# A change to a kernel

A Trainium2 kernel in Tile. Each change is traced through the code before it is run; then its result is given, and at the end why.

## The inputs

From the reference program:

~~~python
D_MODEL = 1024
BATCH = 1
SEQ = 256
DEPTH = 2
HEAD_DIM = 64
ROPE_THETA = 10000.0
SWA_HEADS = 16
SWA_KV_HEADS = 4
SWA_WINDOW = 128
SWA_BLOCK = 128
SWA_Q = SWA_HEADS * HEAD_DIM
SWA_KV = SWA_KV_HEADS * HEAD_DIM
SWA_IN = SWA_Q + 2 * SWA_KV
NSA_HEADS = 16
NSA_KV_HEADS = 4
CMP_LEN = 32
CMP_STRIDE = 16
CMP_HIDDEN = 256
SEL_BLOCK = 64
SEL_TOPN = 16
NSA_WINDOW = 512
NSA_QCHUNK = 32
SEL_FORCE = 1e4
NSA_Q = NSA_HEADS * HEAD_DIM
NSA_KV = NSA_KV_HEADS * HEAD_DIM
NSA_IN = NSA_Q + 6 * NSA_KV + 3 * NSA_HEADS
D_FF = 3584
N_EXPERTS = 8
TOP_K = 2
DN_ALPHA = (2 * DEPTH) ** 0.25
DN_BETA = (8 * DEPTH) ** -0.25
LN_EPS = 1e-5
NEG_INF = -1e30
N_EVEN = (DEPTH + 1) // 2
N_ODD = DEPTH // 2
kernel_name = 'hybrid_swa_sink_nsa_moe_deepnorm'
~~~

The reference program's inputs, by name, type and shape:

~~~text
x: float32 [1, 256, 1024]
a_w_in: float32 [1, 1024, 1536]
a_w_out: float32 [1, 1024, 1024]
a_sinks: float32 [1, 16]
b_w_in: float32 [1, 1024, 2608]
b_w_out: float32 [1, 1024, 1024]
b_cmp_pos_k: float32 [1, 32, 64]
b_cmp_pos_v: float32 [1, 32, 64]
b_cmp_k_w1: float32 [1, 2048, 256]
b_cmp_k_w2: float32 [1, 256, 64]
b_cmp_v_w1: float32 [1, 2048, 256]
b_cmp_v_w2: float32 [1, 256, 64]
ffn_w_gate: float32 [1, 1024, 3584]
ffn_w_up: float32 [1, 1024, 3584]
ffn_w_down: float32 [1, 3584, 1024]
moe_router: float32 [1, 1024, 8]
moe_w_gate: float32 [1, 8, 1024, 3584]
moe_w_up: float32 [1, 8, 1024, 3584]
moe_w_down: float32 [1, 8, 3584, 1024]
ln_gain: float32 [2, 2, 1024]
ln_bias: float32 [2, 2, 1024]
~~~

## The kernel

This version passes the check below. Parts that the changes do not touch are left out, as marked.

~~~python
from contextlib import ExitStack
import numpy as np
import concourse.bass as bass
import concourse.tile as tile
from concourse import mybir
from concourse._compat import with_exitstack
F32 = mybir.dt.float32
F32R = mybir.dt.float32r
BF16 = mybir.dt.bfloat16
I32 = mybir.dt.int32
U32 = mybir.dt.uint32
AF = mybir.ActivationFunctionType
OP = mybir.AluOpType
AX = mybir.AxisListType
P = 128
S = 256
NT = S // P
D = 1024
KT = D // P
HD = 64
NH = 16
NKV = 4
G = NH // NKV
DFF = 3584
FC = 512
NFC = DFF // FC
NE = 8
CMP_LEN = 32
CMP_STRIDE = 16
NCMP = (S - CMP_LEN) // CMP_STRIDE + 1
CP = 16
CMP_HID = 256
SWA_IN = 1536
NSA_IN = 2608
SCALE = HD ** -0.5
ALPHA = 4 ** 0.25
EPS = 1e-5
NEG = -1e30
# ... lines 39 to 61 stand in the diff
    inv = f32(1.0) / (f32(10000.0) ** (np.arange(0, HD, 2, dtype=f32) / f32(HD)))
    ang = np.arange(S, dtype=f32)[:, None] * inv[None, :].astype(f32)
    cos, sin = np.cos(ang).astype(f32), np.sin(ang).astype(f32)
    rope = np.stack([np.concatenate([cos, cos], 1), np.concatenate([-sin, sin], 1)], 1)
    rope = np.concatenate([rope, rope * f32(SCALE)], 1)
    i, j = np.arange(P)[:, None], np.arange(P)[None, :]
    tri = np.where(j <= i, 0.0, NEG)
    upper = np.where(j > i, 0.0, NEG)
    masks = np.stack([np.concatenate([tri] * 4, 1),
                      np.concatenate([upper, tri] * 2, 1)], 1)
    eye = np.eye(P)
    before = (i < j) * 1.0
    bf = np.concatenate([eye, before, np.ones((P, P)), masks.reshape(P, -1)], 1)
    c = np.arange(CP)[None, :]
    seen = ((CMP_STRIDE * c + CMP_LEN - 1 <= np.arange(S)[:, None]) & (c < NCMP)) * 1.0
    cmp_mask = np.stack([np.where(seen > 0, 0.0, NEG), seen], 1)
    fl = np.concatenate([eye, np.broadcast_to(j + 1, (P, P)), np.broadcast_to(np.arange(NE)[None, :], (P, NE)),
                         np.full((P, 1), -0.5), (i // CP == np.arange(8)[None, :]) * 1.0], 1)
    return {"rope": rope.astype(f32), "cbf": bf.astype(bf16), "cf": fl.astype(f32),
            "cmask": cmp_mask.astype(f32)}
@with_exitstack
def trunk(ctx: ExitStack, tc: tile.TileContext, a, out, dbg=None):
    nc = tc.nc
    dbg = dbg or {}
    PE, ACT, DVE, POOL, SP = nc.tensor, nc.scalar, nc.vector, nc.gpsimd, nc.sync
    const = ctx.enter_context(tc.tile_pool(name="const", bufs=1))
    act = ctx.enter_context(tc.tile_pool(name="act", bufs=1))
    wts = ctx.enter_context(tc.tile_pool(name="wts", bufs=1))
# ... lines 90 to 109 stand in the diff
    def new_raw():
        pool, n = state["more"] or (None, 0)
        if state["there"] < n:
# ... lines 113 to 132 stand in the diff
        if exact:
            n, cols = raw.shape[1:]
            hi, lo = (wts.tile([P, PART], F32R, name=x, tag=x, bufs=LIVE)[:, :n * cols]
# ... lines 136 to 142 stand in the diff
            ready.append((raw,))
        load()
    def feed():
        for _ in feed_steps():
            pass
    def take(count=1, spare=None):
        spare = max(0, LIVE - count) if spare is None else spare
        while (raws or state["loaded"] < len(order)) and len(ready) < count + spare:
# ... lines 151 to 154 left out
    def mm3(ps, lhs, w, first, last):
        (xh, xl), (wh, wl) = lhs, w
        PE.matmul(ps, xh, wh, start=first, stop=False)
        PE.matmul(ps, xh, wl, start=False, stop=False)
        PE.matmul(ps, xl, wh, start=False, stop=last)
    def gemm(ps, T, part, k0, kt, cols=slice(None)):
        wh, wl = part
        for k in range(wh.shape[1]):
            mm3(ps, (T[0][:, k0 + k, :], T[1][:, k0 + k, :]), (wh[:, k, cols], wl[:, k, cols]),
                k0 + k == 0, k0 + k == kt - 1)
    def new_T():
        return tuple(act.tile([P, KT, P], F32R, name=n, tag=n, bufs=2) for n in ("Th", "Tl"))
    def transposed(src):
        T = new_T()
        for h in range(2):
            ps = bank().rearrange("p (k t) -> p k t", k=4)
            for k in range(4):
                PE.transpose(ps[:, k, :], src[:, (4 * h + k) * P:(4 * h + k + 1) * P], ident)
            split(T[0][:, 4 * h:4 * h + 4, :], T[1][:, 4 * h:4 * h + 4, :], ps)
        return T
    class Lazy(dict):
        def __init__(self, make):
            super().__init__()
            self.make = make
        def __missing__(self, t):
            self[t] = self.make(t)
            return self[t]
    def project(Ts, width, outs, whole=0, fine=False):
        def add(t, part, k0):
            for k in range(0, part[0].shape[1], 1 if fine else KT):
                gemm(outs[t], Ts[t], [x[:, k:k + 1] for x in part] if fine else part, k0 + k, KT)
                yield
        outs.update({t: bank()[:, :width] for t in range(NT)})
        k0 = 0
        if whole:
            Ts[0]
            parts = take(whole)
            for t in range(NT):
                for i, part in enumerate(parts):
                    yield from add(t, part, i * KT // whole)
        while not whole and k0 < KT:
            part, = take()
            for t in range(NT):
                yield from add(t, part, k0)
            k0 += part[0].shape[1]
# ... lines 200 to 202 left out
    def after(n, g):
        for _ in range(n):
            yield
        yield from g
    def every(n, g):
        while True:
            for _ in range(n - 1):
                yield
            if next(g, g) is g:
                return
            yield
    def timed(*what):
        for k in range(max(k for k, _ in what) + 1):
            for step, g in what:
                if step == k:
                    next(g, None)
            yield
    def weave(main, *side):
        for _ in main:
            for g in side:
                next(g, None)
        return side
    def together(*gens):
        gens = list(gens)
        while gens:
            gens = [g for g in gens if next(g, gens) is not gens]
    def together_gen(*gens):
        gens = list(gens)
        while gens:
            gens = [g for g in gens if next(g, gens) is not gens]
            yield
    def run(*gens):
        for g in gens:
            yield from g
    class Norm:
        def __init__(self, xs, i, j):
            self.xs = xs
            self.at = i, j
            self.st = [act.tile([P, 2, 6], F32, name="st", bufs=2) for _ in range(NT)]
        def load(self, gain, bias):
            i, j = self.at
            self.gain, self.bias = gain, bias
            for dst, src in ((gain, a["ln_gain"]), (bias, a["ln_bias"])):
                ACT.dma_start(dst, src[i, j:j + 1, :].to_broadcast([P, D]))
        def load_raw(self):
            gb = wts.tile([P, PART], F32, name="raw", tag="raw", bufs=RAW)
            self.load(gb[:, :D], gb[:, D:])
            return self
        def add(self, t, h, ps):
            s = slice(h * 512, (h + 1) * 512)
            DVE.scalar_tensor_tensor(self.xs[t][:, s], self.xs[t][:, s], ALPHA, ps, op0=OP.mult, op1=OP.add)
            self.stats(t, h)
        def stats(self, t, h):
            DVE.bn_stats(self.st[t][:, h, :], self.xs[t][:, h * 512:(h + 1) * 512])
        def moments(self, t):
            mv = act.tile([P, 4], F32, name="mv", bufs=2)
            DVE.bn_aggr(mv[:, 0:2], self.st[t])
# ... lines 260 to 272 stand in the diff
            self.apply(t)
    def out_half(oTs, norm, Ts):
        ps = [bank() for _ in range(NT)]
        parts = take(2, 1)
        for t in range(NT):
            for i, part in enumerate(parts):
                gemm(ps[t], oTs[t], part, i * KT // 2, KT)
            norm.add(t, 1, ps[t])
            norm.close(t, Ts)
    def keep(name, xs):
        if name in dbg:
            for t in range(NT):
                SP.dma_start(dbg[name][t * P:(t + 1) * P, :], xs[t])
    def rotate(pool, ps, t, n, scaled=0):
        A, B = (pool.tile([P, 8, HD], F32, name="rot", tag="pt", bufs=PT)[:, :n, :] for _ in range(2))
        H = HD // 2
        def tab(k, lo, hi):
            return rope[:, t, 2 * scaled + k, lo:hi].unsqueeze(1).to_broadcast([P, n, hi - lo])
        DVE.tensor_tensor(A, ps, tab(0, 0, HD), op=OP.mult)
        DVE.tensor_tensor(B[:, :, :H], ps[:, :, H:], tab(1, 0, H), op=OP.mult)
        DVE.tensor_tensor(B[:, :, H:], ps[:, :, :H], tab(1, H, HD), op=OP.mult)
        DVE.tensor_tensor(A, A, B, op=OP.add)
        return A
    def four_T(src):
        pb = bank().rearrange("p (k t) -> p k t", k=4)
        for g in range(4):
            PE.transpose(pb[:, g, :], src[:, g].rearrange("p a d -> p (a d)"), ident)
        return pb
    def queries(pool, dst, ps, t, gap=1):
        q = rotate(pool, ps.rearrange("p (h d) -> p h d", d=HD), t, 8, 1)
        qs = pool.tile([P, 8, 2, HD], F32R, name="qs", tag="p", bufs=PB)
        split(qs[:, :, 0, :], qs[:, :, 1, :], q)
        for _ in range(gap):
            yield
        for h in (0, 4):
            ACT.activation(dst[:, h:h + 4, :], four_T(qs[:, h:h + 4].bitcast(F32)), AF.Copy)
# ... lines 309 to 317 left out
    def attention(units, done):
        units = list(units)
        n = len(units)
        for i in range(n + LAG + 1):
            for back in (1, LAG, 0, LAG + 1):
                if 0 <= i - back < n:
                    next(units[i - back], None)
                    if back == LAG + 1:
                        done(i - back)
            yield
    def out_first(oTs, norm):
        ps, cur = [], []
        def add(j):
            if j == 0:
                ps.extend(bank() for _ in range(NT))
# ... lines 333 to 335 left out
            for t in range(NT):
                mm3(ps[t], (oTs[t][0][:, j, :], oTs[t][1][:, j, :]), (wh[:, j % 4, :], wl[:, j % 4, :]),
                    j == 0, j == KT - 1)
                if j == KT - 1:
                    norm.add(t, 0, ps[t])
        return add
    def pairs(units, oTs, norm):
        add = out_first(oTs, norm)
        every, ends = [], {}
        for j in range(KT):
            every += units(j)
            ends[len(every) - 1] = j
        def done(i):
            if ends.get(i, 0) > 0:
                add(ends[i] - 1)
# ... lines 351 to 358 stand in the diff
    def plan_swiglu(w):
        back = None
        for wg, wu, wd in w:
            for c in range(NFC):
                f = slice(c * FC, (c + 1) * FC)
                plan(wg[:, f])
                plan(wu[:, f])
                if back is not None:
                    plan(back)
                back = wd[f, :]
        plan(back)
# ... lines 370 to 373 left out
    plan(wb[:, KC:KC + 512])
    plan(wb[:, :512])
    plan(wb[:, KS:KS + 512])
    for w in w1s:
        plan(w, False)
    for c in (KW, KW + 280):
        plan(wb[:, c:c + 280])
    plan(wb[:, 512:1024])
    for h in range(2):
        plan(wo[:, h * 512:(h + 1) * 512])
# ... lines 384 to 398 stand in the diff
        PT, PB = 6, 6
        kT = pool.tile([P, 2, NKV, S], F32R, name="kT")
        v = pool.tile([P, NT, NKV, HD], F32, name="v")
        qT = [pool.tile([P, NH, P], F32R, name=f"qT{t}") for t in range(NT)]
        def keys_values(ps, t):
            ps = ps.rearrange("p (h d) -> p h d", d=HD)
            ts = slice(t * P, (t + 1) * P)
            ACT.activation(v[:, t], ps[:, NKV:, :], AF.Copy)
            yield from keys(pool, kT[:, 0, :, ts], kT[:, 1, :, ts], ps[:, :NKV, :], t)
        def unit(t, j):
# ... lines 409 to 414 left out
            PE.matmul(ps, identb, (mask_band if t else mask_tri)[:, :2 * nk], start=True, stop=False,
                      skip_group_check=True)
            for i in range(2):
                for part in range(2):
                    PE.matmul(s[:, i, :], qT[t][:, 2 * j + i, :], kT[:, part, g, :nk], start=False,
                              stop=i == 1 and part == 1, skip_group_check=True)
            DVE.tensor_reduce(mx[:, 0, :], s, axis=AX.X, op=OP.max, negate=True)
            DVE.tensor_tensor(mx[:, 1, :], mx[:, 0, :], nsink[:, 1, hs], op=OP.min)
# ... lines 423 to 425 left out
            DVE.tensor_tensor(mx[:, 2, :], mx[:, 1, :], nsink[:, 0, hs], op=OP.add)
# ... lines 427 to 429 left out
            for i in range(2):
                DVE.tensor_scalar(p[:, i, :], p[:, i, :], mx[:, 5, i:i + 1], None, op0=OP.mult)
            yield
            pb = bank()[:, :2 * nk]
            for k in range(t + 1):
                for i in range(2):
                    n = 2 * k + i
                    PE.transpose(pb[:, n * P:(n + 1) * P], p[:, i, k * P:(k + 1) * P], ident)
            pt = pool.tile([P, 2 * S], F32, name="pt", tag="pt", bufs=PT)[:, :2 * nk]
            ACT.activation(pt, pb, AF.Copy)
            yield
            po = bank()
            for k in range(t + 1):
                for i in range(2):
                    n = 2 * k + i
                    PE.matmul(po[i * HD:(i + 1) * HD, :P], v[:, k, g, :], pt[:, n * P:(n + 1) * P],
# ... lines 446 to 464 stand in the diff
                for t in range(n):
                    for i, part in enumerate(parts):
                        gemm(ps[t], Ts[t], part, i * KT // 2, KT)
            else:
                for i in range(2):
                    part, = take()
                    for t in range(n):
                        gemm(ps[t], Ts[t], part, i * KT // 2, KT)
        def down(c, hTs, ys, last, between=None):
            def add(t, i, part):
                for k in range(2):
                    for o in range(2):
                        mm3(ys[t][o], (hTs[t][0][:, 2 * i + k, :], hTs[t][1][:, 2 * i + k, :]),
                            (part[0][:, k, o * 512:(o + 1) * 512], part[1][:, k, o * 512:(o + 1) * 512]),
                            c == 0 and i + k == 0, c == NFC - 1 and i + k == 2)
# ... lines 480 to 486 left out
            else:
# ... lines 488 to 490 left out
                for t in range(n):
                    for i, part in enumerate(parts):
                        add(t, i, part)
                    late.append(last(t, ys[t]))
# ... lines 495 to 498 left out
        back, late = None, []
        for job, (Ts, follow, last) in enumerate(jobs):
            ys = None
            for c in range(NFC):
                gs = [bank() for _ in range(n)]
                gate_up(gs, Ts, c == 0)
# ... lines 505 to 511 stand in the diff
                gate_up(us, Ts, False)
# ... lines 513 to 529 stand in the diff
                follow(c)
                back = (lambda between=None, c=c, hTs=hTs, ys=ys, last=last:
# ... lines 532 to 537 stand in the diff
        def add_ffn(t, ys):
# ... lines 539 to 554 stand in the diff
        posT = pool.tile([P, 2, CMP_LEN // 2], F32, name="posT")
        posn = pool.tile([CMP_LEN // 2, 2, P], F32, name="posn", tag="pt", bufs=PT)
        for k, pos in enumerate(("b_cmp_pos_k", "b_cmp_pos_v")):
            ACT.dma_start(posn[:, k, :], a[pos][0].rearrange("(k s) d -> k (s d)", s=2))
        w2 = pool.tile([P, 6, HD], F32, name="w2", tag="pt", bufs=PT)
        wk2, wv2 = w2[:, :4].rearrange("p (k e) d -> p k e d", k=2), w2[:, 4:]
        for e in range(2):
            ACT.dma_start(wk2[:, :, e, :], a["b_cmp_k_w2"][0].rearrange("(k p) d -> p k d", p=P))
        ACT.dma_start(wv2, a["b_cmp_v_w2"][0].rearrange("(k p) d -> p k d", p=P))
        gate = pool.tile([P, NT, NH, 3], F32, name="gate")
        kT = pool.tile([P, 2, NKV, 2, S], F32R, name="kT")
        v = pool.tile([P, NT, 2, NKV, HD], F32, name="v")
        qT = [pool.tile([P, NH, P], F32R, name=f"qT{t}") for t in range(NT)]
        kcc = pool.tile([P, NKV, 2, CP], F32R, name="kcc")
        vcc = pool.tile([P, 2, 4, 2, HD], F32, name="vcc")
        cT = wts.tile([P, 2, NKV, S], F32, name="cT", tag="raw", bufs=RAW)
        def blocks_in(ps, t):
            ps = ps.rearrange("p (h d) -> p h d", d=HD)
            ds = []
            for k in range(2):
                src = rotate(pool, ps[:, :NKV, :], t, NKV) if k == 0 else ps[:, NKV:, :]
                d = pool.tile([P, NKV, 2, HD], F32, name="d", tag="pt", bufs=PT)
                ACT.activation(d, twice(src), AF.Copy)
                ds.append(d)
# ... lines 579 to 581 left out
        def compress():
            C = NKV * CP
# ... lines 584 to 589 left out
            for k in range(2):
                X = Xs[:, k]
                POOL.memset(X[:, CMP_LEN // 4:, :, NCMP:], 0.0)
                for s in range(2):
                    rows = slice(s * HD, (s + 1) * HD)
                    for hf in range(2):
                        n, ls = CP - hf, slice(hf * 8, (hf + 1) * 8)
                        src = cT[rows, k].rearrange("p g (c l) -> p g l c", l=CMP_STRIDE)[:, :, s::2, hf:]
# ... lines 598 to 694 left out
        def unit(t, j, heads):
# ... lines 696 to 733 left out
            for m, (i, br, k) in enumerate(steps):
                h = heads[i]
                PE.matmul(po[h * HD:(h + 1) * HD, :], v[:, k, br, g, :], pt[:, m * P:(m + 1) * P],
                          start=k + br == 0, stop=False, skip_group_check=True)
            if heads[-1] == 1:
                PE.matmul(po, vcc[:, j // 4, j % 4].rearrange("p e d -> p (e d)"), pcT[:, t, j // 4, :], start=False,
                          stop=True, skip_group_check=True)
                split(oTs[t][0][:, j, :], oTs[t][1][:, j, :], po)
        kc, q0, ks, kw, gs, q1 = ({} for _ in range(6))
        for _ in project(Ts, 512, kc, 2):
            pass
        comp = compress()
        together(*weave(project(Ts, 512, q0), run(*(blocks_in(kc[t], t) for t in range(NT)), one(comp))))
        together(*weave(project(Ts, 512, ks),
                        run(one(comp), *(queries(pool, qT[t][:, 0:8, :], q0[t], t) for t in range(NT)))))
        sel = [selected(ks[t], t) for t in range(NT)]
        for g in sel:
            next(g)
        next(comp)
        together(*sel)
        next(comp)
        state["ahead"] = RAW
        together(*weave(project(Ts, 280, kw), one(comp)))
        win = [window(kw[t], t) for t in range(NT)]
        together(*weave(project(Ts, 280, gs, fine=True),
                        timed((0, win[0]), (1, win[1]), (W0, win[0]), (W1, win[1]), (C0, comp), (C1, comp))))
        oTs = Lazy(lambda t: new_T())
        norm = Norm(xs, 1, 0)
        att = pairs(lambda j: [unit(1, j, (0,)), unit(1, j, (1,)), unit(0, j, (0, 1))], oTs, norm)
        cmp0 = compressed(0)
        rest = weave(project(Ts, 512, q1, fine=True),
                     timed((0, cmp0), *((1, window_gates(gs[t], t)) for t in range(NT)), (2, cmp0), (3, cmp0),
                           (CT, cmp0)),
# ... lines 767 to 772 stand in the diff
        norm.load(gb[:, :D], gb[:, D:])
    load_more()
# ... lines 775 to 781 stand in the diff
    asb = moe.tile([P, NT, NE], BF16, name="asb")
    x3p = [moe.tile([P, 3, D], BF16, name=f"x3p{t}") for t in range(NT)]
    zs, yTs, logits = {}, {}, {}
    def centre(t, mv):
        zs[t] = act.tile([P, D], F32, name="z", tag="Th", bufs=2)
        for h in range(2):
            s = slice(h * 512, (h + 1) * 512)
            DVE.tensor_scalar(zs[t][:, s], xs[t][:, s], mv[:, 0:1], mv[:, 3:4], op0=OP.subtract, op1=OP.mult)
    def turn(t):
        yT = yTs[t] = act.tile([P, KT, P], F32, name="yT", tag="Tl", bufs=2)
        for h in range(2):
            ps = bank().rearrange("p (k t) -> p k t", k=4)
            for k in range(4):
                PE.transpose(ps[:, k, :], zs[t][:, (4 * h + k) * P:(4 * h + k + 1) * P], ident)
            for k in range(4):
                i = 4 * h + k
                if t and h:
                    DVE.tensor_scalar(yT[:, i, :], ps[:, k, :], gbT[:, 0, i:i + 1], gbT[:, 1, i:i + 1],
                                      op0=OP.mult, op1=OP.add)
                else:
                    ACT.activation(yT[:, i, :], ps[:, k, :], AF.Identity, scale=gbT[:, 0, i:i + 1],
                                   bias=gbT[:, 1, i:i + 1])
    def router(t):
        logits[t] = bank()[:, :NE]
        for k in range(KT):
            PE.matmul(logits[t], yTs[t][:, k, :], rt[:, k, :], start=k == 0, stop=k == KT - 1)
    def top2(t):
        DVE.max(top[:, t], logits[t])
        DVE.max_index(idx[:, t], top[:, t], logits[t])
        DVE.tensor_tensor(hot[:, t], iota8.unsqueeze(1).to_broadcast([P, 2, NE]),
                          idx[:, t, :2].unsqueeze(2).to_broadcast([P, 2, NE]), op=OP.is_equal)
        DVE.tensor_tensor(asb[:, t], hot[:, t, 0], hot[:, t, 1], op=OP.add)
        DVE.tensor_tensor(asg[:, t], hot[:, t, 0], hot[:, t, 1], op=OP.add)
    def place(t):
        ps = bank()[:, :NE]
        for k in range(t):
            PE.matmul(ps, ones, asb[:, k, :], start=k == 0, stop=False)
        PE.matmul(ps, before, asb[:, t, :], start=t == 0, stop=True)
        DVE.scalar_tensor_tensor(slot[:, t], ps, 1.0, asg[:, t], op0=OP.add, op1=OP.mult)
    def share():
# ... lines 822 to 828 stand in the diff
        DVE.tensor_scalar_add(f, e, 1.0)
# ... lines 830 to 838 stand in the diff
        DVE.tensor_copy(gates[:, :, :, 0], g)
        yield
        DVE.tensor_tensor(rest, g, gates[:, :, :, 0], op=OP.subtract)
        yield
        DVE.tensor_copy(gates[:, :, :, 1], rest)
        yield
        DVE.tensor_tensor(gates[:, :, :, 2], rest, gates[:, :, :, 1], op=OP.subtract)
    def natural(t):
# ... lines 847 to 853 stand in the diff
        if k == 0:
            DVE.tensor_tensor(zs[t][:, s], xs[t][:, s], x3p[t][:, 0, s], op=OP.subtract)
            ACT.activation(x3p[t][:, 1, s], zs[t][:, s], AF.Copy)
        else:
            DVE.tensor_tensor(x3p[t][:, 2, s], zs[t][:, s], x3p[t][:, 1, s], op=OP.subtract)
    class Expert:
        def __init__(self, slot_e, gate_e):
            self.slot, self.gate = slot_e, gate_e
            self.banks = {}
# ... lines 863 to 871 stand in the diff
            def product(ps, h, k, part, t, **how):
                f = slice((4 * h + k) * P, (4 * h + k + 1) * P)
                PE.matmul(ps[:, k * P:(k + 1) * P], x3p[t][:, part, f], pick[:, t, :], **how)
            choose(0)
            if self.banks:
                yield
                for h in range(2):
                    for part in range(3):
                        for k in range(4):
                            product(self.banks[h], h, k, part, 0, start=False, stop=False, skip_group_check=True)
# ... lines 882 to 884 left out
            if self.banks:
                yield
            for h in range(2):
                if self.banks:
                    ps = self.banks[h]
                    for part in range(3):
                        for k in range(4):
                            product(ps, h, k, part, 1, start=False, stop=part == 2, skip_group_check=True)
# ... lines 893 to 898 left out
                split(*(x[:, 4 * h:4 * h + 4, :] for x in self.T), ps.rearrange("p (k s) -> p k s", k=4))
                yield
            if self.banks:
# ... lines 902 to 907 left out
            self.back = moe.tile([P, NT, P], F32R, name="back", bufs=2)
# ... lines 909 to 914 left out
        def combine(self, _, ys):
            yh, yl = (act.tile([P, D], F32R, name=x, tag=x, bufs=2) for x in ("Th", "Tl"))
            for o, y in enumerate(ys):
                s = slice(o * 512, (o + 1) * 512)
                ACT.activation(yh[:, s], y, AF.Identity, scale=self.share)
                DVE.scalar_tensor_tensor(yl[:, s], y, self.share, yh[:, s].bitcast(F32), op0=OP.mult, op1=OP.subtract)
            def add():
                for o in range(2):
                    s = slice(o * 512, (o + 1) * 512)
                    for t in range(NT):
                        ps = bank()
                        PE.matmul(ps, self.back[:, t, :], yh[:, s], start=True, stop=False)
                        PE.matmul(ps, self.back[:, t, :], yl[:, s], start=False, stop=True)
                        DVE.tensor_tensor(acc[t][:, s], acc[t][:, s], ps, op=OP.add)
            return add
    experts = [Expert(lambda t, e=e: slot[:, t, e:e + 1], lambda t, e=e: gates[:, t, e, :])
               for e in range(dbg.get("experts", NE))]
    class Coming:
        def __init__(self, e, steps):
            self.e, self.steps = e, steps
        def __getitem__(self, t):
            next(self.steps, None)
            return self.e.T
        def finish(self):
            for _ in self.steps:
                pass
    coming = [Coming(x, x.gather()) for x in experts]
    ps = [bank() for _ in range(NT)]
    parts = take(2, 1)
    state.update(more=(moe, MORE - 1), ahead=RAW + MORE - 1)
    load()
    for i, part in enumerate(parts):
        gemm(ps[0], oTs[0], part, i * KT // 2, KT)
    with tc.manual_schedule(engines={PE.engine, DVE.engine, POOL.engine, ACT.engine}):
        norm.add(0, 1, ps[0])
# ... lines 950 to 956 stand in the diff
        gemm(ps[1], oTs[1], [x[:, 2:] for x in parts[1]], 6, KT)
        natural(0)
        experts[0].cover()
        router(0)
        norm.add(1, 1, ps[1])
# ... lines 962 to 993 stand in the diff
    if dbg.get("stop") == "x3":
        return
    acc = xs
    ps = bank()
    for t in range(NT):
        PE.matmul(ps[:, :NE], ones, asb[:, t, :], start=t == 0, stop=t == NT - 1)
    most = moe.tile([P, 1], F32, name="most")
    count = moe.tile([P, 1], I32, name="count")
    DVE.tensor_reduce(most, ps[:, :NE], axis=AX.X, op=OP.max)
    DVE.tensor_copy(count, most)
    norm = Norm(xs, 1, 1)
    def job(e):
        def follow(c):
            if e + c == 0:
                for t in range(NT):
                    ACT.activation(acc[t], xs[t], AF.Copy, scale=ALPHA)
# ... lines 1010 to 1021 stand in the diff
            DVE.tensor_scalar_add(slot, slot, -float(CAP))
            with tc.For_i(0, NE, 1) as e:
                own_e = moe.tile([P, NT, 1], F32, name="own_e")
                own_g = moe.tile([P, NT, 1, 3], BF16, name="own_g")
                DVE.tensor_copy(own_e, slot[:, :, bass.ds(e, 1)])
                DVE.tensor_copy(own_g, gates[:, :, bass.ds(e, 1), :])
                x = Expert(lambda t: own_e[:, t, :], lambda t: own_g[:, t, 0, :])
                for _ in x.gather():
                    pass
                del order[:], raws[:], ready[:]
# ... lines 1032 to 1043 stand in the diff
def kernel(**inputs):
    import concourse.bacc as _bacc
    from concourse.bass_utils import run_bass_kernel_spmd as _run
    nc = _bacc.Bacc("TRN2", target_bir_lowering=False, num_devices=1)
    given = {n: np.ascontiguousarray(inputs[n]) for n in _INS}
    given.update(constants())
    arrays, aps = {}, {}
# ... lines 1051 to 1058 left out
~~~

## The check

Each version is built for the chip and then run in the instruction-level simulator with its race detector on. The run must end, and the outputs must be finite and agree with the reference within bounds. A version can fail by a data race, a semaphore race, a deadlock, NaN or inf, wrong values, a read of memory that it has not written, or a refusal by the build. The simulator fills memory that was never written with NaN and refuses most reads of bytes that still belong to an earlier tile. Tile gives a tile its slot at its first write; tiles of one tag take their slots in the order in which the code first writes them, while other ready work may be reordered; a deadlock over slots is found when the kernel is built.

## Change 1, to the kernel above

~~~diff
--- before.py
+++ after.py
@@ -39,23 +39,37 @@
 CAP = 128
 RAW = 7
 LIVE = 3
-MORE = 5
+MORE = 7
 LAG = 3
 NPT = 8
 GRAIN = 8
-AFTER = 2
+AFTER = 0
 EVERY = 3
 COMP1 = 4
-W0 = 9
+W0 = 7
 W1 = 13
 C0 = 6
 C1 = 14
-CT = 9
-D1 = 1
+CT = 11
+D1 = 2
 GAP = 2
 ORD = (0, 1)
 F1 = 4
-F2 = 1
+F2 = 0
+HB = 1
+PKB = 1
+HTB = 1
+F3 = 2
+F4 = 0
+A0 = 1
+GE = 5
+LASTP = 2
+SQ = 3
+SG = 3
+SA = 6
+SE = 5
+SH = 2
+SD = 1
 def constants():
     import ml_dtypes
     f32, bf16 = np.float32, ml_dtypes.bfloat16
@@ -90,20 +104,25 @@
     psum = ctx.enter_context(tc.tile_pool(name="psum", bufs=8, space=bass.MemoryType.PSUM))
     def bank(dtype=F32):
         return psum.tile([P, 512], dtype, name="ps", tag="ps")
-    cbf = const.tile([P, 3 * P + 2 * 512], BF16, name="cbf")
+    cbf = const.tile([P, 3 * P], BF16, name="cbf")
     cf = const.tile([P, 2 * P + NE + 9], F32, name="cf")
-    rope = const.tile([P, NT, 4, HD], F32, name="rope")
-    cmask = const.tile([P, NT, 2, CP], F32, name="cmask")
+    attn = tc.tile_pool(name="attn", bufs=1)
+    passing = attn.__enter__()
+    masks = passing.tile([P, 2 * 512], BF16, name="masks")
+    rope = passing.tile([P, NT, 4, HD], F32, name="rope")
+    cmask = passing.tile([P, NT, 2, CP], F32, name="cmask")
+    nsink = passing.tile([P, 2, NH], F32, name="nsink")
     xs = [act.tile([P, D], F32, name=f"x{t}") for t in range(NT)]
     SP.dma_start(cf[:, :P], a["cf"][:, :P])
-    SP.dma_start(xs[0], a["x"][0, :P, :])
+    for h in range(2):
+        SP.dma_start(xs[0][:, h * 512:(h + 1) * 512], a["x"][0, :P, h * 512:(h + 1) * 512])
     ident, iota1, iota8, mhalf, own = (
         cf[:, :P], cf[:, P:2 * P], cf[:, 2 * P:2 * P + NE], cf[:, 2 * P + NE:2 * P + NE + 1], cf[:, 2 * P + NE + 1:])
     identb, before, ones = cbf[:, :P], cbf[:, P:2 * P], cbf[:, 2 * P:3 * P]
-    mask_tri, mask_band = (cbf[:, 3 * P + 512 * k:3 * P + 512 * (k + 1)] for k in range(2))
-    def split(hi, lo, src, engine=DVE):
-        ACT.activation(hi, src, AF.Copy)
-        engine.tensor_tensor(lo, src, hi.bitcast(F32), op=OP.subtract)
+    mask_tri, mask_band = (masks[:, 512 * k:512 * (k + 1)] for k in range(2))
+    def split(hi, lo, src):
+        state["act"] = ACT.activation(hi, src, AF.Copy)
+        DVE.tensor_tensor(lo, src, hi.bitcast(F32), op=OP.subtract)
     PART = 2048
     order, raws, ready = [], [], []
     state = {"loaded": 0, "ahead": RAW - 2, "more": None, "there": 0, "grain": 1}
@@ -113,20 +132,23 @@
             state["there"] += 1
             return pool.tile([P, PART], F32, name="more", tag="more", bufs=MORE), 1
         return wts.tile([P, PART], F32, name="raw", tag="raw", bufs=RAW), 0
-    def plan(src, exact=True, part=PART):
+    def plan(src, exact=True, pieces=1):
         kt, cols = src.shape[0] // P, src.shape[1]
-        n = max(i for i in range(1, part // cols + 1) if kt % i == 0)
+        n = max(i for i in range(1, PART // cols + 1) if kt % i == 0)
         for k0 in range(0, kt, n):
-            order.append((src[k0 * P:(k0 + n) * P, :], n, cols, exact))
+            order.append((src[k0 * P:(k0 + n) * P, :], n, cols, exact, pieces))
     def load():
         while state["loaded"] < len(order) and len(raws) < state["ahead"]:
-            src, n, cols, exact = order[state["loaded"]]
+            src, n, cols, exact, pieces = order[state["loaded"]]
             state["loaded"] += 1
             raw, there = new_raw()
             raw = raw[:, :n * cols].rearrange("p (k f) -> p k f", k=n)
-            SP.dma_start(raw, src.rearrange("(k p) f -> p k f", p=P))
+            src = src.rearrange("(k p) f -> p k f", p=P)
+            pieces = min(n, pieces if state["loaded"] < len(order) - LASTP else 2)
+            for k in range(0, n, n // pieces):
+                SP.dma_start(raw[:, k:k + n // pieces, :], src[:, k:k + n // pieces, :])
             raws.append((raw, exact, there))
-    def feed_steps(engine=DVE):
+    def feed_steps():
         load()
         raw, exact, there = raws.pop(0)
         state["there"] -= there
@@ -136,7 +158,7 @@
                       .rearrange("p (k f) -> p k f", k=n) for x in ("hi", "lo"))
             step = min(n, state["grain"])
             for k in range(0, n, step):
-                split(hi[:, k:k + step, :], lo[:, k:k + step, :], raw[:, k:k + step, :], engine)
+                split(hi[:, k:k + step, :], lo[:, k:k + step, :], raw[:, k:k + step, :])
                 yield
             ready.append((hi, lo))
         else:
@@ -260,13 +282,14 @@
             DVE.tensor_scalar_add(mv[:, 2:3], mv[:, 1:2], EPS)
             POOL.tensor_tensor(mv[:, 3:4], mv[:, 2:3], mhalf, op=OP.pow)
             return mv
-        def apply(self, t):
+        def apply(self, t, then=lambda s: None):
             mv = self.moments(t)
             for h in range(2):
                 s = slice(h * 512, (h + 1) * 512)
                 v = self.xs[t][:, s]
                 DVE.scalar_tensor_tensor(v, v, mv[:, 0:1], self.gain[:, s], op0=OP.subtract, op1=OP.mult)
                 DVE.scalar_tensor_tensor(v, v, mv[:, 3:4], self.bias[:, s], op0=OP.mult, op1=OP.add)
+                then(s)
         def close(self, t, Ts):
             if t == 1:
                 Ts[0]
@@ -351,8 +374,8 @@
         yield from attention(every, done)
         add(KT - 1)
     wa, wo = a["a_w_in"][0], a["a_w_out"][0]
-    plan(wa[:, 1024:1536], part=PART // 2)
-    for c in (0, 512):
+    plan(wa[:, :512], pieces=2)
+    for c in (1024, 512):
         plan(wa[:, c:c + 512])
     for h in range(2):
         plan(wo[:, h * 512:(h + 1) * 512])
@@ -384,15 +407,15 @@
     plan_swiglu([(a["moe_w_gate"][0, e], a["moe_w_up"][0, e], a["moe_w_down"][0, e])
                  for e in range(dbg.get("experts", NE))])
     Ts = Lazy(lambda t: transposed(xs[t]))
-    state["ahead"] = 2
+    state["ahead"] = A0
     load()
     SP.dma_start(xs[1], a["x"][0, P:, :])
     state["ahead"] = RAW - 2
     load()
     SP.dma_start(cf[:, P:], a["cf"][:, P:])
-    SP.dma_start(cbf, a["cbf"])
+    SP.dma_start(cbf, a["cbf"][:, :3 * P])
+    SP.dma_start(masks, a["cbf"][:, 3 * P:])
     SP.dma_start(rope, a["rope"].rearrange("(t p) k d -> p t k d", p=P))
-    nsink = const.tile([P, 2, NH], F32, name="nsink")
     SP.dma_start(nsink[:, 0, :], a["a_sinks"].to_broadcast([P, NH]))
     DVE.tensor_scalar_mul(nsink[:, 1, :], nsink[:, 0, :], -1.0)
     with tc.tile_pool(name="swa", bufs=1) as pool:
@@ -446,19 +469,23 @@
                               start=k == 0, stop=k == t, skip_group_check=True)
             split(oTs[t][0][:, j, :], oTs[t][1][:, j, :], po[:, :P])
         ps_kv, ps_q = {}, [{}, {}]
-        for _ in project(Ts, 512, ps_kv, 4):
-            pass
-        together(*weave(project(Ts, 512, ps_q[0]), run(*(keys_values(ps_kv[t], t) for t in range(NT)))))
+        with tc.manual_schedule(engines={PE.engine}):
+            for _ in project(Ts, 512, ps_q[0], 2):
+                pass
+        together(*weave(project(Ts, 512, ps_kv),
+                        run(*(queries(pool, qT[t][:, 0:8, :], ps_q[0][t], t) for t in range(NT)))))
         oTs = Lazy(lambda t: new_T())
         norm = Norm(xs, 0, 0).load_raw()
         att = pairs(lambda j: [unit(0, j), unit(1, j)], oTs, norm)
-        rest = weave(project(Ts, 512, ps_q[1]),
-                     run(*(queries(pool, qT[t][:, 0:8, :], ps_q[0][t], t) for t in range(NT))), after(2, att))
-        together(*rest, *(after(t, queries(pool, qT[t][:, 8:16, :], ps_q[1][t], t, 3)) for t in range(NT)))
+        rest = weave(project(Ts, 512, ps_q[1], fine=True),
+                     timed(*((SQ * t + SG * k, g) for t, g in enumerate([keys_values(ps_kv[t], t)
+                                                                       for t in range(NT)]) for k in range(2))),
+                     after(SA, every(SE, att)))
+        together(rest[0], *(after(SD * t, queries(pool, qT[t][:, 8:16, :], ps_q[1][t], t, SH)) for t in range(NT)), att)
     Ts = Lazy(lambda t: transposed(xs[t]))
     out_half(oTs, norm, Ts)
     keep("x1", xs)
-    def swiglu(pool, jobs, n, hbufs):
+    def swiglu(pool, jobs, n, hbufs, spare=None):
         def gate_up(ps, Ts, whole):
             if whole:
                 parts = take(2)
@@ -505,7 +532,7 @@
                 finish()
                 hs = []
                 for t in range(n):
-                    h = pool.tile([P, FC], F32, name="h", bufs=n + 1)
+                    h = pool.tile([P, FC], F32, name="h", bufs=HB if n == 1 else n + 1)
                     ACT.activation(h, gs[t], AF.Silu)
                     hs.append(h)
                 us = [bank() for _ in range(n)]
@@ -513,17 +540,23 @@
                 for t in range(n):
                     DVE.tensor_tensor(hs[t], hs[t], us[t], op=OP.mult)
                 hTs = []
-                def turn():
+                def turn(c=c, job=job):
                     for t in range(n):
                         ps = bank().rearrange("p (k t) -> p k t", k=4)
                         for k in range(4):
                             PE.transpose(ps[:, k, :], hs[t][:, k * P:(k + 1) * P], ident)
-                        hT = [pool.tile([P, 4, P], F32R, name=x, tag=x, bufs=hbufs) for x in ("hTh", "hTl")]
+                        if spare and job == len(jobs) - 1 and c == NFC - 1:
+                            hT = spare()
+                        else:
+                            hT = [pool.tile([P, 4, P], F32R, name=x, tag=x, bufs=hbufs) for x in ("hTh", "hTl")]
                         split(hT[0], hT[1], ps)
                         hTs.append(hT)
-                if back:
+                last_one = job == len(jobs) - 1 and c == NFC - 1
+                if back and (hbufs > n or last_one):
                     back(turn)
                 else:
+                    if back:
+                        back()
                     late.append(turn)
                 if ys is None:
                     ys = [[bank() for _ in range(2)] for _ in range(n)]
@@ -532,6 +565,14 @@
                         down(c, hTs, ys, last if c == NFC - 1 else None, between))
         back()
         finish()
+    rt = const.tile([P, KT, NE], F32, name="rt")
+    gbT = const.tile([P, 2, KT], F32, name="gbT")
+    def load_router(c):
+        if c == 2:
+            with tc.issue_after(state["act"].ins):
+                ACT.dma_start(rt, a["moe_router"][0].rearrange("(k p) e -> p k e", p=P))
+                for k, v in enumerate(("ln_gain", "ln_bias")):
+                    ACT.dma_start(gbT[:, k, :], a[v][1, 0, :].rearrange("(k p) -> p k", p=P))
     with tc.tile_pool(name="ffn", bufs=1) as pool:
         norm = Norm(xs, 0, 1).load_raw()
         Tb = Lazy(lambda t: transposed(xs[t]))
@@ -539,16 +580,11 @@
             for o in range(2):
                 norm.add(t, o, ys[o])
             norm.close(t, Tb)
-        swiglu(pool, [(Ts, lambda c: None, add_ffn)], NT, 2 * NT)
+        swiglu(pool, [(Ts, load_router, add_ffn)], NT, 2 * NT)
     Ts = Tb
     keep("x2", xs)
-    rt = const.tile([P, KT, NE], F32, name="rt")
-    gbT = const.tile([P, 2, KT], F32, name="gbT")
     zeros = const.tile([P, P], BF16, name="zeros")
     POOL.memset(zeros, 0.0)
-    ACT.dma_start(rt, a["moe_router"][0].rearrange("(k p) e -> p k e", p=P))
-    for k, v in enumerate(("ln_gain", "ln_bias")):
-        ACT.dma_start(gbT[:, k, :], a[v][1, 0, :].rearrange("(k p) -> p k", p=P))
     SP.dma_start(cmask, a["cmask"].rearrange("(t p) k c -> p t k c", p=P))
     with tc.tile_pool(name="nsa", bufs=1) as pool:
         PT, PB = NPT, 2
@@ -767,6 +803,7 @@
                      after(AFTER, every(EVERY, att)))
         together(*rest, *(after(D1 * t, queries(pool, qT[t][:, 8:16, :], q1[t], t, GAP)) for t in ORD), att,
                  after(COMP1, compressed(1)))
+    attn.__exit__(None, None, None)
     moe = ctx.enter_context(tc.tile_pool(name="moe", bufs=1))
     def load_more():
         gb = moe.tile([P, PART], F32, name="more", tag="more", bufs=MORE)
@@ -775,7 +812,6 @@
     top, hot, slot = (moe.tile([P, NT] + n, F32, name=name) for name, n in (
         ("top", [8]), ("hot", [2, NE]), ("slot", [NE])))
     gates = moe.tile([P, NT, NE, 3], BF16, name="gates")
-    gate = moe.tile([P, 2, NT, NE], F32, name="gate")
     w2t = moe.tile([P, 4, NT], F32, name="w2t")
     idx = moe.tile([P, NT, 8], U32, name="idx")
     asg = moe.tile([P, NT, NE], F32, name="asg")
@@ -822,7 +858,7 @@
         def b8(x):
             return x.unsqueeze(2).to_broadcast([P, NT, NE])
         d, e, f, r = (w2t[:, k] for k in range(4))
-        g, rest = gate[:, 0], gate[:, 1]
+        g, rest = hot[:, :, 0], hot[:, :, 1]
         DVE.tensor_tensor(d, top[:, :, 1], top[:, :, 0], op=OP.subtract)
         ACT.activation(e, d, AF.Exp)
         yield
@@ -830,9 +866,9 @@
         DVE.reciprocal(f, f)
         yield
         DVE.tensor_tensor(r, e, f, op=OP.mult)
-        DVE.tensor_tensor(g, hot[:, :, 0], b8(f), op=OP.mult)
+        DVE.tensor_tensor(g, g, b8(f), op=OP.mult)
         yield
-        DVE.tensor_tensor(rest, hot[:, :, 1], b8(r), op=OP.mult)
+        DVE.tensor_tensor(rest, rest, b8(r), op=OP.mult)
         yield
         DVE.tensor_tensor(g, g, rest, op=OP.add)
         yield
@@ -847,7 +883,7 @@
         for h in range(2):
             s = slice(h * 512, (h + 1) * 512)
             for x, y, op in ((zs[t], norm.gain, OP.mult), (xs[t], norm.bias, OP.add)):
-                (POOL if t > h else DVE).tensor_tensor(xs[t][:, s], x[:, s], y[:, s], op=op)
+                DVE.tensor_tensor(xs[t][:, s], x[:, s], y[:, s], op=op)
             ACT.activation(x3p[t][:, 0, s], xs[t][:, s], AF.Copy)
     def rest(t, h, k):
         s = slice(h * 512, (h + 1) * 512)
@@ -863,9 +899,10 @@
         def cover(self):
             for h in range(2):
                 self.banks[h] = bank()
-                PE.matmul(self.banks[h], zeros, cbf[:, :512], start=True, stop=False, skip_group_check=True)
+                PE.matmul(self.banks[h].rearrange("p (k s) -> p k s", k=4), zeros,
+                          identb.unsqueeze(1).to_broadcast([P, 4, P]), start=True, stop=False, skip_group_check=True)
         def gather(self):
-            pick = moe.tile([P, NT, CAP], BF16, name="pick", bufs=2)
+            pick = moe.tile([P, NT, CAP], BF16, name="pick", bufs=PKB)
             self.T = new_T()
             def choose(t):
                 DVE.tensor_scalar(pick[:, t, :], iota1, self.slot(t), None, op0=OP.is_equal)
@@ -950,7 +987,7 @@
         centre(0, norm.moments(0))
         gemm(ps[1], oTs[1], parts[0], 0, KT)
         gemm(ps[1], oTs[1], [x[:, :2] for x in parts[1]], 4, KT)
-        part1 = feed_steps(POOL)
+        part1 = feed_steps()
         for _ in range(F1):
             next(part1)
         turn(0)
@@ -962,32 +999,35 @@
         mv = norm.moments(1)
         rest(0, 0, 0)
         centre(1, mv)
-        for _ in part1:
-            pass
         rest(0, 1, 0)
         top2(0)
         turn(1)
         place(0)
         next(coming[0].steps)
         natural(1)
-        part2 = feed_steps(POOL)
+        part2 = feed_steps()
         for _ in range(F2):
             next(part2)
         rest(0, 0, 1)
         rest(0, 1, 1)
-        for _ in part2:
-            pass
+        for _ in range(F3):
+            next(part1, None)
         router(1)
         next(coming[0].steps)
         top2(1)
         place(1)
         rest(1, 0, 0)
         rest(1, 1, 0)
+        for _ in range(F4):
+            next(part1, None)
         next(coming[0].steps)
         rest(1, 0, 1)
         rest(1, 1, 1)
         next(coming[0].steps)
         next(coming[0].steps)
+        for g in (part1, part2):
+            for _ in g:
+                pass
         together(feed_steps(), share())
     state.update(more=(moe, MORE), ahead=RAW + MORE)
     keep("x3", xs)
@@ -1010,12 +1050,16 @@
                 state["grain"] = GRAIN
             if c == NFC - 2 and e + 1 < len(experts):
                 coming[e + 1].finish()
+            if c == GE and e + 1 == len(experts):
+                state["grain"] = 1
             if c == NFC - 1 and e + 1 == len(experts):
-                state["grain"] = 1
                 load_more()
                 state["more"] = None
         return coming[e], follow, experts[e].combine
-    swiglu(moe, [job(e) for e in range(len(experts))], 1, 2)
+    def last_turned():
+        raw = wts.tile([P, PART], F32, name="raw", tag="raw", bufs=RAW)
+        return [raw[:, k * 512:(k + 1) * 512].bitcast(F32R).rearrange("p (k t) -> p k t", k=4) for k in range(2)]
+    swiglu(moe, [job(e) for e in range(len(experts))], 1, HTB, last_turned if HTB == 1 else None)
     if dbg.get("over", True):
         over = nc.values_load(count[0:1, :], min_val=0, max_val=S)
         with tc.If(over > CAP):
@@ -1032,12 +1076,11 @@
                 state.update(loaded=0)
                 plan_swiglu([tuple(a[w][0, bass.ds(e, 1)].rearrange("a r c -> (a r) c")
                                    for w in ("moe_w_gate", "moe_w_up", "moe_w_down"))])
-                swiglu(moe, [(Lazy(lambda t: x.T), lambda c: None, x.combine)], 1, 2)
+                swiglu(moe, [(Lazy(lambda t: x.T), lambda c: None, x.combine)], 1, HTB)
     for t in range(NT):
         for h in range(2):
             norm.stats(t, h)
-        norm.apply(t)
-        SP.dma_start(out[0, t * P:(t + 1) * P, :], acc[t])
+        norm.apply(t, lambda s, t=t: SP.dma_start(out[0, t * P:(t + 1) * P, s], acc[t][:, s]))
 _INS = ["x", "a_w_in", "a_w_out", "a_sinks", "b_w_in", "b_w_out", "b_cmp_pos_k", "b_cmp_pos_v",
         "b_cmp_k_w1", "b_cmp_k_w2", "b_cmp_v_w1", "b_cmp_v_w2", "ffn_w_gate", "ffn_w_up", "ffn_w_down",
         "moe_router", "moe_w_gate", "moe_w_up", "moe_w_down", "ln_gain", "ln_bias"]
~~~

### Trace

1. Hunks in order.
 - Constants: MORE 5→7, AFTER 0, W0 7, CT 11, D1 2, F2 0, and new HB, PKB, HTB=1, A0=1, GE=5, LASTP=2 and schedule offsets.
 - `cbf` shrinks to 3·128 columns. `masks`, `rope`, `cmask`, `nsink` move to pool "attn", entered by hand and exited before "moe". The `xs[0]` load is halved.
 - `split` stores `state["act"]`; `plan`/`load` gain `pieces`; `feed_steps` loses its engine argument.
 - `apply` gains `then`. The first planned weight is now `wa[:, :512]`, then 1024, then 512.
 - SWA projects queries first, under a manual PE schedule; keys and values come second.
 - `swiglu` gains `spare`, HB and a new turn/back branch; `rt` and `gbT` load inside the FFN.
 - `gate` is replaced by `hot` in place. The `tensor_tensor` calls of `natural` run on DVE only. `cover` takes a broadcast moving operand. `pick` has one buffer.
 - The router section reorders part1 and part2. `last_turned` borrows a "raw" slot. Output stores are halved.

2. Planning order against use. Orders 0.. are `wa[:, :512]`, `wa[:,1024:1536]`, `wa[:,512:1024]`. With cols=512, n = max i ≤ 4 dividing 8 = 4, so each is two parts. `project(Ts,512,ps_q[0],2)` takes two whole parts, with `i * KT // whole` = 0, 4. Then `ps_kv` takes two, then `ps_q[1]` takes two. The consumers `queries(..., ps_q[0][t])` and `keys_values(ps_kv[t])` match the columns: 0:512 are heads 0–7, 1024:1536 are K and V. This closes.

3. Pieces. `pieces = min(n, pieces if loaded < len(order)-LASTP else 2)`. For n=4, pieces 2: k=0,2. For n=1, pieces 1. For `part2`-wide 280 columns: i ≤ 7 dividing 8 gives 4; pieces 1, step 4. An n of 3 with 2 pieces would still cover, since range(0,n,n//2) steps by 1 and slices stay in bounds. At the end of `order`, the last entries are wd: cols 1024, kt=4, n=2; pieces 2. `load` runs while plan is complete, because plans precede `load()`. In the overflow loop, the order is replanned with 7·(2+2+2) entries; same shapes. This closes.

4. Does the "attn" manual scope nest legally? `attn.__enter__()` comes after const, act, wts, psum; "swa", "ffn" and "nsa" open and close inside it; `attn.__exit__` precedes `ctx.enter_context(... "moe")`. The stack order is kept. Any later use of its tiles? After the exit, `identb`, `before`, `ones` are from `cbf`. `cover` now uses `identb` rather than `cbf[:, :512]`, which would have run past 384 columns. `mask_tri`, `rope`, `cmask`, `nsink` are attention uses only. The omitted lines cannot be checked; printed ones are clean.

5. `rt` and `gbT` in const are created while attn, and then nested "ffn", is open or not yet open. Pool const was opened first with bufs=1; the passing code already made `nsink`, `rt` and `zeros` in const after act, wts and psum existed. So const is not sized at its opening, and late tiles are accepted. `zeros` still does so after the FFN.

6. `load_router(c)`: `if c == 2` uses `state["act"].ins`. `split` has run by then, so the key exists, provided `ACT.activation` returns an object with `.ins`. `issue_after(ins)` takes an instruction and adds a NoSync edge to those traced on ins's engine, ACT; the DMAs are on ACT. `with ...: ACT.dma_start` matches. The manual-schedule code uses `PE.engine`; whether the returned wrapper carries `.ins` rests on the builder. `follow(c)` is called once per c in 0..6, so c=2 happens once. The DMAs have shapes as before.

7. `manual_schedule(engines={PE.engine})` around query projection. It contains `Ts[0]` transposes, splits on ACT/DVE through `take`, and PE matmuls. In `project`, `outs.update` allocates two banks; `Ts[0]` transposes using two banks; `take(2)` feeds. Trace order of PE: transposes of xs[0], then gemm t=0 part 0, part 1, then `Ts[1]` transposes, gemm t=1. Banks: two outputs plus two, two: 6 of 8. `LIVE`=3, with `take(2)`: spare 1; three parts fed and three hi/lo slots. The third needs no release. Raw ahead is 5 of 7. No cycle.

8. SWA bank pressure. ps_q[0] holds 2, ps_kv project takes 2 (4), queries take `four_T` banks transiently. `weave(project(ps_kv), run(queries...))`: yields are two parts × two t = 4. Then `together` drains the rest of `run`. So ps_q[0] is fully read here. Next `project(ps_q[1], fine=True)`: yields 16 (2 parts × 2 t × 4). `timed`: (0,kv0),(SG=3,kv0),(SQ=3,kv1),(6,kv1). `keys_values` writes `v[:,t]` and runs `keys`, which is defined in omitted lines. `timed` gives each generator exactly two `next` calls; whether `keys` has at most one yield before its last write decides completeness. Does `together(rest[0], ...)` drain `timed` further? `rest[0]` is the timed generator; `timed` only gives the two calls. The passing NSA code uses windows with two calls each (W0, W1 after 0, 1), but the yields inside `keys` are not printed. Keys called with one gap yield is plausible; this stays open on unseen lines. Note that window in NSA gets calls (0) and (W0): two calls, and if it delegates to `keys`, one yield suffices. The same two-call pattern fits.

9. When does attention start? `after(SA=6, every(SE=5, att))`: weave trips 0..5 are waits; `every` gives 4 empty yields then one att step. First att step at trip 6+4=10, the second at trip 15. kT is written by kv0 at trip 3, kv1 at trip 6. Unit (0,0) reads kT t=0, qT[0][:,0:2], both emitted earlier. Is trip 15 reached? Trips are 0..15. Then `together(rest[0], after(0,queries(q1,0)), after(1,...), att)`: `rest[0]` timed finishes. att was at two steps. Queries 0 with gap SH=2 finish at round 3; query 1 at round 4. Units for heads 8+ are j≥4: units index 8 onward, reached att step 8+. Each round gives one att step, so step 2 in round 1, step 8 in round 7. Queries for t=0, t=1 write in rounds 3 and 4. Order is sound. `every`'s wrapper is abandoned, and `att` itself goes on; at trip 15 it has just advanced and is not executing. Closed.

10. Bank slots in that phase: ps_q[1] 2, ps_kv at most 2 until trip 3, attention from trip 10: kv is released by then. `out_first` first takes two banks when add(0) fires, after ends.get(i)>0, i.e. the unit for j=1 is done, about step 6, in round 5. ps_q[1] is read by round 1 and 2 rotations. Its slots free. `take` for `wo` inside follows both query parts. Fine. "pt" tag with PT=6: rotations hold A and B each; queries use rotate then `qs` from "p" with PB=6, held across SH yields: two at most. With two, this stays at or below 6; a first write waiting on an older reader later in emission is the only cycle. `qs` readers come 2 rounds later: at most 2 are live. Closes.

11. FFN: n=2, hbufs=4 so hbufs>n, old branch. MoE: n=1, HTB=1, `hbufs > n` false, so `back()` runs the previous down first, then `late.append(turn)`. `hs` has HB=1: h of chunk c+1 is first written after gate; `finish()` comes after gate_up and before `h` allocation, and runs turn c, reading `hs`. But `turn` closes over `hs` and `hTs` late: those names are locals of `swiglu`, and `finish()` runs before `hs = []` rebinds, so the old list is read. `hTs` was bound as a default in `back` and is the same list until rebinding after. `c` and `job` are default-bound since by finish the loop has moved on. Good.

12. `back()` for chunk c−1 then runs before turn c in emission, so hT's single slot: down(c−1) reads hT(c−1), then turn c writes. Order is sound. `late` at job end: down with `last` appends `last(t, ys)`, the combine's add; then turn is appended. At the final chunk `last_one`: `back(turn)` with spare; down(c−1) interleaves turn inside, which writes the borrowed raw, not the occupied hT slot. That is why the spare exists.

13. The spare slot: `wts` "raw" tag, RAW 7. At the last chunk, state `more`=None, all loads issued; `load_more` took a "more" slot for gb. The order of raw first writes: all SP loads were emitted before. At that time remaining raws: back parts. The slot's earlier occupant has its reader in `feed_steps` maybe emitted after. Emission of `turn` occurs inside down(c−1)'s `between`; still unfed is one of the last down's two raws. With 7 raw slots, the reused slot belongs to an older tile already split. Closed. The bitcast F32→F32R: raw is an F32 tile written through an F32R view by ACT and DVE; `hi.bitcast(F32)` in split goes back to F32. In the overflow path spare is None and len(jobs)=1: the last chunk calls `back(turn)` with hbufs=1.

14. Follow that path. `swiglu(moe, [(Lazy…)], 1, HTB)`: at c=6, `last_one` is true, `back and (... or last_one)` true, `back(turn)`: down(5) with `between`. If `between` (turn 6) is emitted before any of down 5's reads of hT(5), the hT slot at bufs=1 is wanted for hT(6) while reads of hT(5) come later on PE. Within `turn`: `hT = pool.tile(... bufs=1)`, whose first write in `split` needs hT(5) released, whose readers include down 5's later matmuls. PE order: turn's transposes precede those matmuls, but do not depend on the split. So ACT's split waits on PE's down 5 matmuls, which need `take` parts split on ACT. Under Tile's scheduler, "other ready work may be reordered", so the split may be delayed behind the feed. The bank is held meanwhile. This block is no manual schedule, so no cycle by itself: down 5 reads hT(5), weights from `take`; neither depends on turn 6. Slots compare by tag order: the hi/lo tag is separate. The build proceeds. Down's placement of `between` is omitted, but either place closes.

15. `share`: `g, rest = hot[:,:,0], hot[:,:,1]`, in place multiplies. Are `hot` readers done? `top2` writes asb and asg from hot earlier. d, e, f, r keep `w2t`. In-place with identical access patterns; fine. Last steps write gates. No later reader of `hot` is printed.

16. `cover`: out `[P,4,P]` view of a bank, moving `identb.unsqueeze(1).to_broadcast([P,4,P])`, BF16 with zero step, 512 columns, stationary zeros. Reads of identb are finite; a bank of zeros results. Legal shapes. `start=True` clears the bits of the full bank.

17. Router block under manual_schedule on PE, DVE, POOL, ACT: program order is issue order there, so slot cycles matter. part1 `next` F1=4 with grain unknown; part1's hi/lo slots with LIVE=3: parts of oTs (2, spare 1) use 3 slots. part1 = `feed_steps()` pops: `take(2,1)` left one ready, so slots are 3 used; part1 allocates the 4th, waiting for parts[0], read by gemm(ps[1], parts[0]), emitted before. part2 takes the 5th, needing parts[1]'s slot, whose last reader `gemm(ps[1], … x[:, 2:])` precedes. F2=0 so part2 starts at the drain. Then `together(feed_steps(), share())` allocates a 6th, wanting the slot of the spare ready part, the third part. Its reader is gate_up in swiglu, after. Before the change the same call existed, with part1 and part2 fed alike, so counts are unchanged: ready 1 + part1 + part2 + feed = 4 against LIVE=3? `take(2,1)`: loop feeds `while len(ready) < count+spare`=3, then pops two, leaving one. So four tiles want three slots: unless the third feed is held outside. The final feed would wait on gate_up's PE reads emitted after the block. Its ACT write is inside the manual block; PE's gate_up comes later and depends on parts 1 and 2 (ready), not this write. ACT after it: `share`'s Exp is interleaved behind; gate_up needs T from gather, whose splits were emitted earlier. So waiting is no cycle. It matches the passing code.

18. Is part1's order now cyclic? F3=2 next, then the remainder after the fifth `coming[0].steps`. `next(part1, None)` interleaves part1's splits; `part2 = feed_steps()` is a generator, popping only when first advanced, at the end after part1 has popped, so order is kept. Ready appends in order. The lo subtract runs on DVE; no PE use inside the block depends on part1. DVE writing wait only on gemm(parts[0]) emitted earlier. Closed.

19. `natural` on DVE: GpSimd removed, same operands. `pick` PKB=1: choose(0) of expert e+1 writes after expert e's gather readers, including the back transposes in omitted lines; `coming[e+1].finish()` occurs when e's gather is done. Sound. In the overflow loop too.

20. Memory: attn release frees about 2048+2048+256+128 bytes; MORE adds two slots of 8 KiB; `gate` 128, `pick` 512, h 2 KiB, hT 4 KiB and cbf's 2 KiB are given back. 2·8192=16384 against roughly 2048+2048+256+128 (from const) + 128+512+2048+4096 = 11264. Net growth in the MoE phase is about 5 KiB; `act` and omitted tiles prevent a total being formed.

21. The `ahead` values follow MORE: `RAW+MORE-1`=13, more count 6 slots plus gb. `new_raw` tests `there < n`. After `load_more` for gb, MORE slots are 7; with gb in one, 6 loads; consistent. At the end `load_more()` reuses a "more" slot: needs one free; state `more` is None afterward. As loads are exhausted, it waits on older parts already fed or late ones. The moment c==6, e==7: no raw is unfed; with the 7 "more" slots rotating, the gb tile takes the oldest. gb's load writes on ACT's DMA queue: ACT.dma_start waits for that slot's splits, which stand earlier on ACT and DVE. At `follow(6)`, the final down parts are more recent than the oldest of 7. Closed.

22. Output: `then(s)` stores each half after its final DVE write; Tile orders the DMA. `norm.apply` passes positional lambda. Good.

23. Weighing: no certain fault was met. Riskiest access is the borrowed raw written through F32R as hT, closed by the seven-slot order of first writes and `last_one` routing. Remaining risks are SBUF space in the MoE phase, and `keys` needing just two calls. The forecast is a pass.

Verdict before the run: it passes the check (chance of passing: 71 in 100).

### Result

The version passed the check.

## Why change 1 passed

A near version was refused by the build:

~~~text
IndexError: slice (None, Some(512), None) for dimension 1 is out of range [0, 384] for [128, 384]
  line 1087, in kernel: trunk(tc, aps, out)
  line 987, in trunk: experts[0].cover()
  line 894, in cover: PE.matmul(self.banks[h], zeros, cbf[:, :512], start=True, stop=False, skip_group_check=True)
~~~

From that version to this one (the hunks that bear on the fault; 10 others are left out):

~~~diff
--- before.py
+++ after.py
@@ -892,7 +900,8 @@
             for h in range(2):
                 self.banks[h] = bank()
-                PE.matmul(self.banks[h], zeros, cbf[:, :512], start=True, stop=False, skip_group_check=True)
+                PE.matmul(self.banks[h].rearrange("p (k s) -> p k s", k=4), zeros,
+                          identb.unsqueeze(1).to_broadcast([P, 4, P]), start=True, stop=False, skip_group_check=True)
         def gather(self):
-            pick = moe.tile([P, NT, CAP], BF16, name="pick", bufs=2)
+            pick = moe.tile([P, NT, CAP], BF16, name="pick", bufs=PKB)
             self.T = new_T()
             def choose(t):
~~~

The riskiest join is between the narrowed constant and `cover`. `cbf` is now `[P, 3 * P]`, so 384 columns, because the masks moved to `masks` in the "attn" pool, which is exited before "moe" opens. The router still has to give `experts[0].cover()` a moving operand of 512 columns, one whole bank.

The line that keeps this right is `identb.unsqueeze(1).to_broadcast([P, 4, P])`: 4 × 128 = 512 columns out of the first 128 of `cbf`, which `SP.dma_start(cbf, a["cbf"][:, :3 * P])` fills. The output is viewed as `[P, 4, P]` to match. The stationary operand `zeros` makes every product zero. `start=True` marks the group's first matmul, which by the Trainium skill's page "PSUM — Partial Sum Buffer" clears the bits of the whole bank on the quadrants it writes; the later `start=False` products then add to zeros.

The near version had the 384-column `cbf` but kept `cbf[:, :512]`. The builder stopped in `cover` with "out of range [0, 384] for [128, 384]". The deciding rule is the message's: a slice must lie inside the tile's shape. In the kernel before the change the same slice was legal, since `cbf` had 3·128 + 2·512 = 1408 columns. The near version was refused at build, so its other differing lines were not run.

On a chip. No chip run of this version is shown, and a pass in the simulator leaves that open.

The trace in hindsight. The forecast was right. Step 4 decided it: it named `cbf[:, :512]` as running past 384 columns, and step 16 counted the replacement as 512.

Step 10 is false: "about step 6, in round 5". `done` runs at `back == LAG + 1` = 4, and the units of j=1 end at index 3, so `add(0)` comes at i = 7, round 6; the banks still close.

Step 13 is false in its order: `back(turn)` stands before `follow(c)`, so at the last chunk the raw slot is borrowed before `load_more()` runs and before `state["more"] = None`. `gb` has the tag "more", so the count of raw slots does not change.

Step 18 is false where it says that `next(part1, None)` interleaves part1's splits. The part has n = 4, and the `F1` = 4 plain `next(part1)` calls need a grain of 1, so all four splits are emitted before `turn(0)`; the first of the `F3` calls only appends to `ready` and runs `load()`. The order still closes.

Steps 8 (yields in `keys`), 13 (which raws are unfed) and 14 (place of `between`) rested on left-out lines; steps 5 and 6 on builder behaviour. The pass settles the space doubt of step 20, whose 11264 bytes and 5 KiB recount correctly, and the two calls to `keys_values`. It does not show whether the overflow branch of step 14 was executed.

To carry over. When a packed constant tile is split and narrowed, recount every slice of the old tile against the new width, above all slices that used it only as filler of a needed size, as `cover` did with `cbf[:, :512]`.
